# A change to a kernel

A Trainium2 kernel in raw Bass. Each change is traced through the code before it is run; then its result is given, and at the end why.

## The inputs

From the reference program:

~~~python
D_MODEL = 2048
BATCH = 1
SEQ = 512
DEPTH = 1
DEC_BATCH = 8
DEC_SEQ = 8
PAST_LEN = 1024
PAGE_SIZE = 128
MIX_WIDTH = D_MODEL
GLA_WIDTH = MIX_WIDTH // 2
SWA_WIDTH = MIX_WIDTH - GLA_WIDTH
GLA_HEADS = 4
GLA_DK = (GLA_WIDTH // 2) // GLA_HEADS
GLA_DV = GLA_WIDTH // GLA_HEADS
GLA_GATE_RANK = 16
GLA_TAU = 16.0
GLA_CHUNK = 64
SWA_HEAD_DIM = 64
SWA_HEADS = SWA_WIDTH // SWA_HEAD_DIM
SWA_KV_HEADS = 2
SWA_GROUP = SWA_HEADS // SWA_KV_HEADS
WINDOW = 128
SWA_BLOCK = WINDOW
ROPE_THETA = 10000.0
PEER_N_KEYS = 128
PEER_EXPERTS = PEER_N_KEYS * PEER_N_KEYS
PEER_HEADS = 8
PEER_QDIM = 128
PEER_HALF = PEER_QDIM // 2
PEER_TOPK = 16
PEER_TOKEN_BLOCK = 128
EPS = 1e-6
NEG_INF = -1e30
PROJ_SPLITS = (GLA_HEADS * GLA_DK,
               GLA_HEADS * GLA_DK,
               GLA_WIDTH,
               GLA_WIDTH,
               GLA_GATE_RANK,
               SWA_WIDTH,
               SWA_KV_HEADS * SWA_HEAD_DIM,
               SWA_KV_HEADS * SWA_HEAD_DIM)
def setup_inputs(seed: int = 0) -> dict:
    key = jax.random.key(seed)
    ks = jax.random.split(key, 20)
    f = jnp.float32
    n = lambda i, shape, scale: jax.random.normal(ks[i], shape, f) * scale
    win_c = min(WINDOW, PAST_LEN)
    return {
        'x_prompt': n(0, (BATCH, SEQ, D_MODEL), 1.0),
        'x_sample': n(1, (DEC_BATCH, DEC_SEQ, D_MODEL), 1.0),
        'state_gla': n(2, (DEPTH, DEC_BATCH, GLA_HEADS, GLA_DK, GLA_DV), 0.5),
        'cache_win_k': n(3, (DEPTH, DEC_BATCH, win_c, SWA_KV_HEADS, SWA_HEAD_DIM), 1.0),
        'cache_win_v': n(4, (DEPTH, DEC_BATCH, win_c, SWA_KV_HEADS, SWA_HEAD_DIM), 1.0),
        'g_attn': 1.0 + n(5, (DEPTH, D_MODEL), 0.02),
        'w_in': n(6, (DEPTH, D_MODEL, PROJ_WIDTH), D_MODEL ** -0.5),
        'w_gate_up': n(7, (DEPTH, GLA_GATE_RANK, GLA_HEADS * GLA_DK), GLA_GATE_RANK ** -0.5),
        'b_gate': n(8, (DEPTH, GLA_HEADS * GLA_DK), 0.1),
        'g_gla_out': 1.0 + n(9, (DEPTH, GLA_DV), 0.02),
        'attn_sinks': n(10, (DEPTH, SWA_HEADS), 0.5),
        'w_out': n(11, (DEPTH, MIX_WIDTH, D_MODEL), MIX_WIDTH ** -0.5),
        'g_ffn': 1.0 + n(12, (DEPTH, D_MODEL), 0.02),
        'w_peer_q': n(13, (DEPTH, D_MODEL, PEER_HEADS * PEER_QDIM), D_MODEL ** -0.5),
        'peer_sub_keys': n(14, (DEPTH, PEER_HEADS, 2, PEER_N_KEYS, PEER_HALF), PEER_HALF ** -0.5),
        'peer_u': n(15, (DEPTH, PEER_EXPERTS, D_MODEL), D_MODEL ** -0.5),
        'peer_v': n(16, (DEPTH, PEER_EXPERTS, D_MODEL), PEER_HEADS ** -0.5),
        'g_final': 1.0 + n(17, (D_MODEL,), 0.02),
    }
def setup_inputs(seed=0):
    import zlib
    import numpy as np
    out = dict(_drawn_inputs(seed))
    spreads = {}
    factors = {'g_gla_out': 3.362, 'attn_sinks': 7.112, 'g_final': 7.967, 'g_ffn': 3.727}
    for name, (base, spread) in spreads.items():
        noise = np.random.default_rng([zlib.crc32(name.encode()), seed]).standard_normal(out[name].shape)
        drawn = base * np.exp(spread * noise) if base else spread * noise
        out[name] = __import__('jax').numpy.asarray(drawn.astype(out[name].dtype))
    for name, factor in factors.items():
        out[name] = (out[name] * factor).astype(out[name].dtype)
    return out
~~~

## The kernel

This version passes the check below. Parts that the changes do not touch are left out, as marked.

~~~python
from contextlib import ExitStack
import concourse.bass as bass
from concourse import mybir
ALU = mybir.AluOpType
ACT = mybir.ActivationFunctionType
AX_X = mybir.AxisListType.X
F32 = mybir.dt.float32
F32R = mybir.dt.float32r
U32 = mybir.dt.uint32
P = 128
D = 2048
KC = D // P
SEQ = 512
DEC_BATCH, DEC_SEQ = 8, 8
# ... lines 15 to 17 left out
TILES = 5
STRIDE = (TOKENS - P) // (TILES - 1)
W_IN_SLICES = 14
HALF = TOKENS // 2
HI, LO = 0, 1
# ... lines 23 to 27 left out
SWA_HEADS, HD, KV = 16, 64, 2
PAIRS = SWA_HEADS // 2
WINDOW = 128
# ... lines 31 to 39 left out
PROJ = SV0 + KV * HD
N_KEYS = 128
PHEADS = 8
TOPK = 16
# ... lines 44 to 47 left out
def stage(nc):
    ctx = ExitStack()
    sems = []
    def clear():
        nc.clear_and_free_semaphores(sems)
        nc.all_engine_barrier()
    ctx.callback(clear)
    def sb(name, shape, dt=F32):
        return ctx.enter_context(nc.sbuf_tensor(name, shape, dt))
    def sem(name):
        sems.append(nc.alloc_semaphore(name))
        return sems[-1]
    return ctx, sb, sem
# ... lines 61 to 71 left out
def product(pe, out, stationary, moving):
    for k in range(KC):
        for n, (a, b) in enumerate(PASSES):
            last = pe.matmul(out, stationary(a, k), moving(b, k), start=(k == 0 and n == 0),
                             stop=(k == KC - 1 and n == len(PASSES) - 1))
    return last
def norm_transpose(nc, c, name, src, gain, weights, first):
    ctx, sb, sem = stage(nc)
    with ctx:
        rows = sb(name + "_rows", [P, 2, D])
# ... lines 82 to 86 left out
        summed, meaned, rooted, inverted = (sem(name + "_" + s) for s in ("summed", "meaned", "rooted", "inverted"))
        scaled_ready, turned, moved, rounded, split = (
            sem(name + "_" + s) for s in ("scaled_ready", "turned", "moved", "rounded", "split"))
        first_here, first_rounded, first_split = (sem(name + "_first_" + s) for s in ("here", "rounded", "split"))
        const_here = sem(name + "_const_here")
        consts = [(c.ident, c.d.ident), (c.g_attn, c.d.g_attn), (c.g_ffn, c.d.g_ffn)]
        block = ctx.enter_context(nc.Block())
        raw, hi, lo = first
        @block.gpsimd
        def _(pool):
            pool.wait_ge(loaded[0], 16)
            pool.sem_inc(c.held, 1)
            pool.dma_start(raw[:, :, :], weights[0]).then_inc(first_here, 16)
            with pool.Fori(0, TILES - 1) as i:
                pool.wait_ge(first_rounded, i + 1)
                pool.sem_inc(c.held, 1)
                at = slice(None), bass.ds(i * 4, 4), slice(None)
                pool.tensor_tensor(lo[at], raw[at], hi[at].bitcast(F32), ALU.subtract).then_inc(first_split, 1)
        @block.sync
        def _(sp):
            def load(i, s, more):
                sp.wait_ge(scaled_ready, i + 1)
                sp.sem_inc(c.held, 1)
                sp.dma_start(rows[:, s, :], src[bass.ds(i * STRIDE, P), :]).then_inc(loaded[s], 16)
            each_tile(sp, load)
# ... lines 112 to 183 left out
    ctx, sb, sem = stage(nc)
    with ctx:
        slices, cols = weights.shape[0], weights.shape[3]
        raw = [first[0], sb(name + "_raw", [P, KC, cols])]
        w = [[first[1 + part], sb(name + tag, [P, KC, cols], F32R)] for part, tag in ((HI, "_hi"), (LO, "_lo"))]
        out = sb(name + "_out", [P, TILES, cols])
        raw_here = [sem(f"{name}_raw_here{s}") for s in range(2)]
        rounded, split = sem(name + "_rounded"), sem(name + "_split")
        stored, out_free = [[sem(f"{name}_{x}{t}") for t in range(TILES)] for x in ("stored", "out_free")]
        summed, moved = sem(name + "_summed"), sem(name + "_moved")
        block = ctx.enter_context(nc.Block())
        @block.sync
        def _(sp):
            def load(n, s, more):
                if more:
                    sp.wait_ge(split, n + 1)
                    sp.sem_inc(c.held, 1)
                    sp.dma_start(raw[1 - s][:, :, :], weights[bass.ds(n + 1, 1)].rearrange("a p k n -> (a p) k n")).then_inc(raw_here[1 - s], 16)
            in_pairs(sp, slices, load)
# ... lines 203 to 215 left out
        def _(act):
            def hi(n, s, more):
                if more:
                    act.wait_ge(raw_here[1 - s], n * 8 + (16 - 8 * s))
                    act.wait_ge(summed, n * TILES + 2 * TILES)
                    act.activation(w[HI][1 - s][:, :, :], raw[1 - s][:, :, :], ACT.Copy).then_inc(rounded, 1)
            in_pairs(act, slices, hi)
# ... lines 223 to 251 left out
    ctx, sb, sem = stage(nc)
    with ctx:
        raw = sb("mh_raw", [P, 2, KC, P])
# ... lines 255 to 262 left out
        rounded, split, summed, moved = sem("mh_rounded"), sem("mh_split"), sem("mh_summed"), sem("mh_moved")
        squared, tallied, cleared, whole = sem("mh_squared"), sem("mh_tallied"), sem("mh_cleared"), sem("mh_whole")
        meaned, rooted, inverted, scaled = sem("mh_meaned"), sem("mh_rooted"), sem("mh_inverted"), sem("mh_scaled")
        hi_ready, lo_ready, lo_too = sem("mh_hi_ready"), sem("mh_lo_ready"), sem("mh_lo_too")
        block = ctx.enter_context(nc.Block())
        first_here, first_rounded, first_split = (sem("mh_first_" + s) for s in ("here", "rounded", "split"))
        first_raw, first_hi, first_lo = first
# ... lines 270 to 275 left out
        def _(sp):
            def load(n, s, more):
                sp.wait_ge(split, n + 1)
                sp.sem_inc(c.held, 1)
                sp.dma_start(raw[:, s], c.d.w_out[bass.ds(n, 1)].rearrange("a p k n -> (a p) k n")).then_inc(here[s], 16)
                sp.sem_inc(c.held, 1)
                sp.dma_start(h_t[:, bass.ds(n, 1), :], c.d.x_t[:, bass.ds(n, 1), :]).then_inc(here[s], 16)
            in_pairs(sp, KC, load)
            sp.dma_start(first_raw[:, :, :], next_weights[0]).then_inc(first_here, 16)
# ... lines 285 to 315 left out
            def step(n, s, more):
                if more:
                    lo(n + 1, 1 - s)
                pool.wait_ge(squared, n + 1)
                pool.wait_ge(tallied, n + 2)
                pool.sem_inc(c.held, 1)
                pool.tensor_tensor(squares, squares, square[:, s, :], ALU.add).then_inc(tallied, 1)
# ... lines 323 to 332 left out
            def step(n, s, more):
                dve.wait_ge(here[s], n * 16 + 16 * (2 - s))
                for half in range(2):
                    dve.wait_ge(summed, n * 2 + (4 + half + 1))
                    dve.sem_inc(c.held, 1)
                    columns = h_t[:, bass.ds(n, 1), half * HALF:(half + 1) * HALF]
                    dve.tensor_tensor(columns, c.bank[:, 2 * s + half, 0:HALF].unsqueeze(1), columns, ALU.add).then_inc(moved, 1)
# ... lines 340 to 367 left out
            def step(n, s, more):
                pe.wait_ge(split, n + 3)
                for half in range(2):
                    pe.wait_ge(moved, n * 2 + (half + 1))
                    product(pe, c.bank[:, 2 * s + half, 0:HALF], lambda part, k: w[part][:, s, k, :],
                            lambda part, k: c.act[part][:, k, half * HALF:(half + 1) * HALF]).then_inc(summed, 1)
# ... lines 374 to 380 left out
def attend(nc, c, kind):
# ... lines 382 to 384 left out
    CL = GLA_CHUNK if prompt else DEC_SEQ
# ... lines 386 to 388 left out
    ctx, sb_, sem_ = stage(nc)
    per = {}
    def sb(name, shape, dt=F32):
        return sb_(kind + "_" + name, shape, dt)
    def sem(name, n=1):
        s = sem_(kind + "_" + name)
        per[id(s)] = n
        return s
    with ctx:
# ... lines 398 to 450 left out
        const_here = sem("const_here")
# ... lines 452 to 475 left out
        kept, stored = sem("kept", 3), sem("stored")
        new_here = sem("new_here", 32 * NB)
        old_here = sem("old_here", 16 * 5)
        first_ready = sem("first_ready")
        k2_ready = sem("k2_ready", NB)
        block = ctx.enter_context(nc.Block())
        b0, b2, b3, b7 = (c.bank[:, n, :] for n in (0, 2, 3, 7))
        def wait(eng, s, i, n=None):
# ... lines 484 to 543 left out
            def load(t, dst, src, here, first, end):
                at = bass.ds(t * P, P) if prompt else slice(SEQ, TOKENS)
                sp.sem_inc(c.held, 1)
                sp.dma_start(dst[0:T, first:end], src[at, first:end]).then_inc(here, 16)
# ... lines 548 to 893 left out
        def _(pe):
# ... lines 895 to 903 left out
            def linear_attention(i):
# ... lines 905 to 921 left out
                if prompt:
                    for n, bank in ((0, 4), (1, 0)):
                        rows = slice(n * CL, (n + 1) * CL)
# ... lines 925 to 958 left out
            def scores_of_keys(i):
# ... lines 960 to 967 left out
                if prompt:
# ... lines 969 to 974 left out
                    for h in range(SWA_HEADS):
# ... lines 976 to 978 left out
                        rows = slice(par * HD, (par + 1) * HD)
# ... lines 980 to 983 left out
                else:
# ... lines 985 to 998 left out
                    for b in range(NB):
                        n = b // 2
                        wait(pe, k_t_ready, i, b + 1)
                        for g in range(KV):
                            for par in range(2):
                                rows = slice(par * HD, (par + 1) * HD)
# ... lines 1005 to 1052 left out
            def body(i):
# ... lines 1054 to 1060 left out
                else:
                    linear_attention(i)
                    turn_linear(i)
                    scores_of_keys(i)
# ... lines 1065 to 1075 stand in the diff
        @block.sync
        def _(sp):
            def load(h, s, more):
                if more:
                    sp.wait_ge(split, h + 1)
                    sp.sem_inc(c.held, 1)
                    sp.dma_start(raw[1 - s][:, :, :], c.d.w_peer_q[bass.ds(h + 1, 1)].rearrange("a p k n -> (a p) k n")).then_inc(raw_here[1 - s], 16)
            in_pairs(sp, PHEADS, load)
        @block.scalar
        def _(act):
            def hi(h, s, more):
                if more:
                    act.wait_ge(raw_here[1 - s], h * 8 + (16 - 8 * s))
                    act.wait_ge(summed, h * 2 + 4)
                    act.activation(w[HI][1 - s][:, :, :], raw[1 - s][:, :, :], ACT.Copy).then_inc(rounded, 1)
            in_pairs(act, PHEADS, hi)
        @block.gpsimd
        def _(pool):
            def lo(h, s, more):
                if more:
                    pool.wait_ge(rounded, h + 1)
                    pool.tensor_tensor(w[LO][1 - s][:, :, :], raw[1 - s][:, :, :], w[HI][1 - s][:, :, :].bitcast(F32),
                                       ALU.subtract).then_inc(split, 1)
            in_pairs(pool, PHEADS, lo)
# ... lines 1100 to 1111 left out
        def _(pe):
            def products(h, s, more):
                pe.wait_ge(split, h + 2)
                for n in range(2):
                    pe.wait_ge(moved, h * 2 + (n + 1))
                    product(pe, c.bank[:, 2 * s + n, 0:HALF], lambda part, k: w[part][s][:, k, :],
                            lambda part, k: c.act[part][:, k, n * HALF:(n + 1) * HALF]).then_inc(summed, 1)
            pe.sem_inc(summed, 4)
            in_pairs(pe, PHEADS, products)
SPARSE = 2 * P
AHEAD = -(-N_KEYS * SPARSE // TOKENS)
# ... lines 1123 to 1145 stand in the diff
        rank = sb("rt_rank", [P, 2, SEL], U32)
        rankf = sb("rt_rankf", [P, 2, SEL])
        rank16 = sb("rt_rank16", [P, TOPK])
        number = sb("rt_number", [P, N_KEYS])
# ... lines 1150 to 1160 stand in the diff
        compared, summed, gated, tallied = (
            sem("rt_" + x) for x in ("compared", "summed", "gated", "tallied"))
# ... lines 1163 to 1203 stand in the diff
                act.wait_ge(scored, i + 1)
                act.activation(query[:, :, :], c.query_t[:, :, ROUTE_TILES[i]:ROUTE_TILES[i] + P], ACT.Copy).then_inc(query_ready, 1)
# ... lines 1206 to 1212 stand in the diff
            def u_hi(r, s, h):
                act.wait_ge(raw_here[s], r * 8 + 8 * (2 - s))
# ... lines 1215 to 1240 stand in the diff
                    scores(i + 1)
# ... lines 1242 to 1249 stand in the diff
                for h in range(2):
# ... lines 1251 to 1264 stand in the diff
            def steps(instructions):
                for make in instructions:
# ... lines 1267 to 1341 left out
            def keep(d):
                at = ROUTE_TILES[SPARSE_TILES + d] - SPARSE
                dve.wait_ge(turned, d + 1)
                dve.tensor_copy(c.picks_t[:, :, at:at + P],
# ... lines 1346 to 1352 stand in the diff
            dve.tensor_tensor(own[:, :], c.ident[:, :], number[:, :], ALU.mult).then_inc(token_ready, 1)
# ... lines 1354 to 1358 left out
            def turn(i):
# ... lines 1360 to 1364 left out
                if i < SPARSE_TILES:
                    addresses(i)
                else:
                    keep(i - SPARSE_TILES)
            pick_keys(0)
# ... lines 1370 to 1375 stand in the diff
                pe.wait_ge(query_ready, i + 1)
                pe.wait_ge(score_ready, i + 1)
                for h in range(PHEADS):
                    for half in range(2):
                        rows = slice(64 * half, 64 * half + 64)
# ... lines 1381 to 1384 left out
            def turn_picks(i):
                pe.wait_ge(gated, i + 1)
                pe.wait_ge(tallied, i * 2 + 2)
                if i > SPARSE_TILES:
                    pe.wait_ge(moved, i - SPARSE_TILES)
# ... lines 1390 to 1404 stand in the diff
            pe.sem_inc(hot_ready, 2)
            scores(0)
            rows(pe, 0, EARLY_ROWS, row)
# ... lines 1408 to 1511 stand in the diff
        fetched = sb("fetched", [P, 2, D])
        total = sb("total", [P, D])
        at = sb("at", [P, 2, 2 * FETCH], U32)
        hot_s = sb("hot_s", [P, FETCH])
        coef_s = sb("coef_s", [P, FETCH])
        u_here, v_here, fetched_here = [[sem(f"{x}_here{s}") for s in range(2)] for x in ("u", "v", "fetched")]
        g_here, hot_s_here, at_ready = sem("g_here"), sem("hot_s_here"), sem("at_ready")
        u_rounded, u_split, v_rounded, v_split = sem("u_rounded"), sem("u_split"), sem("v_rounded"), sem("v_split")
        dotted, hot_ready, weighed = sem("dotted"), sem("hot_ready"), sem("weighed")
# ... lines 1521 to 1523 left out
        block = ctx.enter_context(nc.Block())
        row_elements = sparse_hot(c).unsqueeze(1)
        def v_slot(part, s):
            return c.act[part][:, 8 * s:8 * s + 8, 0:SPARSE]
        def v_chunk(part, s, r, m):
            return c.act[part][:, 8 * s + 2 * r + m // 2, m % 2 * P:m % 2 * P + P]
        @block.sync
# ... lines 1531 to 1537 stand in the diff
                    "(r e) d -> e r d", e=P)).then_inc(v_here[s], 16)
            def load_gates(n):
# ... lines 1540 to 1551 stand in the diff
            load_gates(2)
            for n in range(6, 8):
                sp.wait_ge(u_split, n - 1)
                load_u(n, n % 2)
# ... lines 1556 to 1575 left out
        def _(pool):
# ... lines 1577 to 1602 left out
            def store(i):
                pool.wait_ge(taken, (i + 1) * SEL + 2)
                pool.dma_start(c.d.proj[i * P:(i + 1) * P, 0:D], total[:, :]).then_inc(total_stored, 16)
# ... lines 1606 to 1614 left out
            store(1)
            pool.wait_ge(total_stored, 32)
        @block.scalar
        def _(act):
# ... lines 1619 to 1625 stand in the diff
                act.activation(v_slot(HI, s), raw_v[:, s].rearrange("e r (a d) -> e (r a) d", d=SPARSE), ACT.Copy).then_inc(v_rounded, 1)
            def gelu(n, r):
                act.wait_ge(dotted, n + 3)
                act.activation(hot[:, r, :], c.bank[:, r % 2, 0:DENSE], ACT.Gelu).then_inc(hot_ready, 1)
            def coef_hi(b):
# ... lines 1631 to 1640 stand in the diff
            coef_hi(0)
            def turn(b, last):
                for q in range(ROWS):
                    if last < 2:
                        if q == 0:
                            act.wait_ge(coef_split, b + 1)
                        gelu(b * ROWS + (q + 4), q)
# ... lines 1648 to 1654 stand in the diff
                turn(b, 0)
            turn(BLOCKS - 2, 1)
            turn(BLOCKS - 1, 2)
        @block.vector
# ... lines 1659 to 1665 stand in the diff
                                  v_slot(HI, s).bitcast(F32), ALU.subtract).then_inc(v_split, 1)
            def weigh(n, r, loads):
                dve.wait_ge(hot_ready, n + 1)
                dve.wait_ge(g_here, loads)
                x = hot[:, r, :].rearrange("p (g t) -> p g t", t=GROUP)
                dve.tensor_tensor(x, x, gates[:, :, r % 2, :], ALU.mult).then_inc(weighed, 1)
# ... lines 1672 to 1686 left out
            def add(b, q, m):
                dve.wait_ge(mixed, b * (ROWS * CHUNKS) + (q * CHUNKS + m + 1 + CHUNKS))
                y = c.y_t[:, q * CHUNKS + m, :]
                dve.tensor_tensor(y, y, c.bank[:, 4 + m, 0:DENSE], ALU.add).then_inc(added, 1)
# ... lines 1691 to 1693 left out
            dve.sem_inc(coef_s_ready, 1)
# ... lines 1695 to 1702 stand in the diff
            weigh(3, 3, 32)
# ... lines 1704 to 1733 left out
        def _(pe):
            def dots(n, s, reused=True):
# ... lines 1736 to 1742 stand in the diff
                for m in range(CHUNKS):
                    pe.wait_ge(added, b * (ROWS * CHUNKS) + (q * CHUNKS + m + 1))
                    for r in range(ROWS):
                        for n, (a, z) in enumerate(PASSES):
                            last = pe.matmul(c.bank[:, 4 + m, 0:DENSE], v_chunk(a, q % 2, r, m), coef[z][:, r, :],
# ... lines 1748 to 1761 left out
def finish(nc, c):
    ctx, sb, sem = stage(nc)
    with ctx:
        h = sb("fi_h", [P, 2, KC, P])
        rows = sb("fi_rows", [P, SPARSE_TILES, D])
# ... lines 1767 to 1771 left out
        summed, meaned, rooted, inverted, scaled = (sem("fi_" + s) for s in ("summed", "meaned", "rooted", "inverted", "scaled"))
        h_here, stored = [[sem(f"fi_{x}{s}") for s in range(2)] for x in ("h_here", "stored")]
        block = ctx.enter_context(nc.Block())
# ... lines 1775 to 1779 left out
        def _(sp):
            sp.dma_start(rows[:, :, :], c.d.proj[0:SPARSE, 0:D].rearrange("(i p) d -> p i d", p=P)).then_inc(rows_here, 16)
            for i, at in enumerate(ROUTE_TILES):
                if i >= 2:
                    sp.wait_ge(turned, i - 1)
                sp.dma_start(h[:, i % 2], c.d.h_t[:, :, at:at + P]).then_inc(h_here[i % 2], 16)
        @block.gpsimd
        def _(pool):
            for i, at in enumerate(ROUTE_TILES):
                pool.wait_ge(scaled, i + 1)
                skip = ROUTE_TILES[i - 1] + P - at if i else 0
                pool.dma_start(c.d.y[at + skip:at + P, :], out[skip:P, i % 2, :]).then_inc(stored[i % 2], 16)
            for s in range(2):
                pool.wait_ge(stored[s], 16 * ((TILES + 1 - s) // 2))
# ... lines 1794 to 1846 left out
def build(nc, d):
    c = Chip()
    c.d = d
    with ExitStack() as ctx:
        c.bank = ctx.enter_context(nc.psum_tensor("bank", [P, 8, 512], F32))
# ... lines 1852 to 1855 left out
        c.held = ctx.enter_context(nc.semaphore("held"))
        c.table = ctx.enter_context(nc.sbuf_tensor("table", [P, SPARSE_TILES * BATCHES + 1, 2 * FETCH], U32))
        c.gate_s = ctx.enter_context(nc.sbuf_tensor("gate_s", [P, SPARSE_TILES * BATCHES, FETCH], F32))
        with ExitStack() as projection:
            first = [projection.enter_context(nc.sbuf_tensor("slice_" + name, [P, KC, PROJ // W_IN_SLICES], dt))
                     for name, dt in (("raw", F32), ("hi", F32R), ("lo", F32R))]
            norm_transpose(nc, c, "norm1", d.x, c.g_attn, d.w_in, first)
# ... lines 1863 to 1879 stand in the diff
    s, t = np.arange(T)[:, None], np.arange(T)[None, :]
# ... lines 1881 to 1893 left out
def _masks():
# ... lines 1895 to 1898 left out
    first = np.where(s >= WINDOW, later, masked)
# ... lines 1900 to 1902 left out
def kernel(**inputs):
# ... lines 1904 to 1915 left out
    def rows(v):
        return put(np.broadcast_to(v.reshape(1, -1), (P, v.size)))
    tri_p, suf_p, ind_p, inside_p, _ = _chunk_arrays(P, GLA_CHUNK)
    tri_s, suf_s, ind_s, inside_s, own = _chunk_arrays(SAMPLES, DEC_SEQ)
    first, later, sample = _masks()
    sinks = a["attn_sinks"][0]
    by_row = sinks.reshape(KV, PAIRS // KV, 2).transpose(0, 2, 1).reshape(-1)
    arrays = {
# ... lines 1924 to 1943 left out
    arrays = {k: put(v) for k, v in arrays.items()}
# ... lines 1945 to 1974 left out
~~~

## The check

Each version is built for the chip and then run in the instruction-level simulator with its race detector on. The run must end, and the outputs must be finite and agree with the reference within bounds. A version can fail by a data race, a semaphore race, a deadlock, NaN or inf, wrong values, a read of memory that it has not written, or a refusal by the build. The simulator fills memory that was never written with NaN and refuses most reads of bytes that still belong to an earlier tile.

## Change 1, to the kernel above

~~~diff
--- before.py
+++ after.py
@@ -1065,11 +1065,10 @@
                     turn_probs(i)
                 mix(i)
             loop(pe, body)
-def expert_queries(nc, c, first):
+def expert_queries(nc, c, slots):
     ctx, sb, sem = stage(nc)
     with ctx:
-        raw = [first[0], sb("pq_raw", [P, KC, P])]
-        w = [[first[1 + part], sb("pq" + tag, [P, KC, P], F32R)] for part, tag in ((HI, "_hi"), (LO, "_lo"))]
+        raw, w = [slot[0] for slot in slots], [[slot[1 + part] for slot in slots] for part in (HI, LO)]
         raw_here = [sem(f"pq_raw_here{s}") for s in range(2)]
         rounded, split, summed, moved = sem("pq_rounded"), sem("pq_split"), sem("pq_summed"), sem("pq_moved")
         block = ctx.enter_context(nc.Block())
@@ -1123,23 +1122,36 @@
 DENSE = TOKENS - SPARSE
 SPARSE_TILES = SPARSE // P
 ROUTE_TILES = (0, P, 2 * P, 3 * P, TOKENS - P)
-EARLY_ROWS = 12
-TILE_ROWS = 16
+EARLY_ROWS = 8
+TILE_ROWS = 12
 FETCH = 8
 BATCHES = SEL // FETCH
+GROUP = 64
+GROUPS = DENSE // GROUP
+STEP = 8
+GROUP_STEPS = GROUP // STEP
+GROUP_ROWS = 12
+LATE = EARLY_ROWS + TILES * TILE_ROWS
+FIRST_ROWS = 2
 def sparse_hot(c):
     return c.d.hot.rearrange("r e t -> (r e t)")[0:N_KEYS * P * SPARSE]
-def route(nc, c, slot0):
+def route(nc, c, raw, u):
     ctx, sb, sem = stage(nc)
     HP = 2 * PHEADS
     with ctx:
-        query = sb("rt_query", [P, PHEADS, P])
-        keys = sb("rt_keys", [P, PHEADS, N_KEYS])
-        score = sb("rt_score", [P, HP, N_KEYS])
+        space = sb("rt_space", [P, N_KEYS * GROUP])
+        out = space[:, :].rearrange("p (i t) -> p i t", t=GROUP)
+        query, keys = (space[:, n * PHEADS * P:(n + 1) * PHEADS * P].rearrange("p (h n) -> p h n", n=P) for n in range(2))
+        score, pair, hit = (space[:, n * HP * P:(n + 1) * HP * P] for n in range(1, 4))
+        score = score.rearrange("p (s n) -> p s n", n=N_KEYS)
+        pair = pair.rearrange("p (h n) -> p h n", h=PHEADS)
+        hits = [x.rearrange("p h (a b) -> p h a b", b=TOPK) for x in (pair, hit.rearrange("p (h n) -> p h n", h=PHEADS))]
+        second = c.query_t[:, :, :].rearrange("p h t -> p (h t)")[:, 0:2 * STEP * N_KEYS].rearrange(
+            "p (s t n) -> p s t n", s=2, t=STEP)
+        first = sb("rt_first", [P, 2, STEP, N_KEYS])
         top = sb("rt_top", [P, HP, TOPK])
         top_at = sb("rt_top_at", [P, HP, TOPK], U32)
         top_atf = sb("rt_top_atf", [P, 2, HP, TOPK])
-        pair = sb("rt_pair", [P, PHEADS, TOPK * TOPK])
         best = sb("rt_best", [P, PHEADS, TOPK])
         best_at = sb("rt_best_at", [P, PHEADS, TOPK], U32)
         weight = sb("rt_weight", [P, 2, PHEADS, TOPK])
@@ -1150,11 +1162,8 @@
         own = sb("rt_own", [P, N_KEYS])
         token = sb("rt_token", [P, SPARSE_TILES])
         expert = sb("rt_expert", [P, 2, SEL])
-        hits = [pair[:, :, :].rearrange("p h (a b) -> p h a b", b=TOPK), sb("rt_hit", [P, PHEADS, TOPK, TOPK])[:, :, :, :]]
         picks = sb("rt_picks", [P, 3, SEL])
         total = sb("rt_total", [P, 2, PHEADS])
-        raw = [slot0[0], sb("rt_raw", [P, KC, P])]
-        u = [[slot0[1 + part], sb("rt_u" + tag, [P, KC, P], F32R)] for part, tag in ((HI, "_hi"), (LO, "_lo"))]
         hot = sb("rt_hot", [P, 2, SPARSE])
         const_here, query_ready, scored, score_ready = sem("rt_const"), sem("rt_query_ready"), sem("rt_scored"), sem("rt_score_ready")
         found, shifted, exped = sem("rt_found"), sem("rt_shifted"), sem("rt_exped")
@@ -1163,41 +1172,54 @@
         turned, moved, tabled, token_ready = (sem("rt_" + x) for x in ("turned", "moved", "tabled", "token_ready"))
         keyed = sem("rt_keyed")
         raw_here, hot_stored = [[sem(f"rt_{x}{s}") for s in range(2)] for x in ("raw_here", "hot_stored")]
-        u_rounded, u_split, dotted, hot_ready = (
-            sem("rt_" + x) for x in ("u_rounded", "u_split", "dotted", "hot_ready"))
+        u_rounded, u_split_pool, u_split_dve, dotted, hot_ready = (
+            sem("rt_" + x) for x in ("u_rounded", "u_split_pool", "u_split_dve", "dotted", "hot_ready"))
+        first_ready, second_ready, arrayed, arrays_moved, gates_stored = (
+            sem("rt_" + x) for x in ("first_ready", "second_ready", "arrayed", "arrays_moved", "gates_stored"))
         block = ctx.enter_context(nc.Block())
         four = [P, PHEADS, TOPK, TOPK]
         halves = [slice(h * (KC // 2), (h + 1) * (KC // 2)) for h in range(2)]
         stored_hot = sparse_hot(c).rearrange("(r e t) -> r e t", e=P, t=SPARSE)
-        late = EARLY_ROWS + TILES * TILE_ROWS
-        def rows(eng, first, end, row):
-            with eng.Fori(first // 2, end // 2) as i:
-                for s in range(2):
-                    row(i * 2 + s, s, True)
-        def last_rows(eng, row):
-            rows(eng, late, N_KEYS - 2, row)
-            for s in range(2):
-                row(N_KEYS - 2 + s, s, False)
-        def rows_of(eng, i, row):
+        def rows(eng, begin, end, row):
+            with eng.Fori(begin // 4, end // 4) as i:
+                for s in range(4):
+                    row(i * 4 + s, s % 2)
+        def tile_rows(eng, i, row):
             rows(eng, EARLY_ROWS + i * TILE_ROWS, EARLY_ROWS + (i + 1) * TILE_ROWS, row)
+        def group_rows(eng, row):
+            with eng.Fori(0, GROUPS - 1) as g:
+                for j in range(GROUP_ROWS):
+                    row(g, j, g * GROUP_ROWS + (LATE + j), j % 2, False)
+            for j in range(GROUP_ROWS):
+                row(GROUPS - 1, j, N_KEYS - GROUP_ROWS + j, j % 2, True)
         @block.sync
         def _(sp):
-            def load(r, s):
-                sp.wait_ge(u_split, r * 2 + 2)
+            def load(row, r, s):
                 sp.sem_inc(c.held, 1)
-                sp.dma_start(raw[s][:, :, :], c.d.u_t[bass.ds(r, 1)].rearrange("a p k e -> (a p) k e")).then_inc(raw_here[s], 16)
-            def row(r, s, more):
-                if more:
-                    load(r + 2, s)
-            sp.dma_start(keys[:, :, :], c.d.sub_keys).then_inc(const_here, 16)
+                sp.dma_start(raw[s][:, :, :], c.d.u_t[bass.ds(row, 1)].rearrange("a p k e -> (a p) k e")).then_inc(raw_here[s], 16)
+            def row(r, s):
+                sp.wait_ge(u_split_pool, r * 2 + 6)
+                load(r + 2, r + 2, s)
+            def group_row(g, j, r, s, last):
+                sp.wait_ge(u_split_dve, r * 2 + (6 - 2 * LATE))
+                if last and j >= GROUP_ROWS - 2:
+                    load(r + 2 - N_KEYS, r + 2, s)
+                else:
+                    load(r + 2, r + 2, s)
+                if j == GROUP_STEPS:
+                    sp.wait_ge(arrays_moved, g * GROUP_STEPS + (GROUP_STEPS + 2))
+                    sp.sem_inc(c.held, 1)
+                    sp.dma_start(c.d.gates[bass.ds(g, 1)].rearrange("a j i t -> (a j) i t"), out).then_inc(gates_stored, 16)
+            sp.dma_start(keys, c.d.sub_keys).then_inc(const_here, 16)
             sp.dma_start(rank16[:, :], c.d.rank16).then_inc(const_here, 16)
             sp.dma_start(number[:, :], c.d.number).then_inc(const_here, 16)
-            load(0, 0)
-            load(1, 1)
-            rows(sp, 0, late, row)
-            last_rows(sp, row)
+            load(0, 0, 0)
+            load(1, 1, 1)
+            rows(sp, 0, LATE, row)
+            group_rows(sp, group_row)
             for s in range(2):
                 sp.wait_ge(hot_stored[s], 8 * N_KEYS + 16)
+            sp.wait_ge(gates_stored, 16 * GROUPS + 16)
         @block.scalar
         def _(act):
             def queries(i):
@@ -1206,7 +1228,7 @@
             def scores(i):
                 act.wait_ge(scored, i + 2)
                 act.wait_ge(keyed, i + 1)
-                act.activation(score[:, :, :], c.bank[:, 0:4, :].rearrange("p b (s n) -> p (b s) n", n=N_KEYS), ACT.Copy).then_inc(score_ready, 1)
+                act.activation(score, c.bank[:, 0:4, :].rearrange("p b (s n) -> p (b s) n", n=N_KEYS), ACT.Copy).then_inc(score_ready, 1)
             def exps(i):
                 act.wait_ge(shifted, i + 3)
                 act.activation(weight[:, i % 2, :, :], weight[:, i % 2, :, :], ACT.Exp).then_inc(exped, 1)
@@ -1215,26 +1237,36 @@
                 act.wait_ge(dotted, r * 2 + (h + 1))
                 act.sem_inc(c.held, 1)
                 act.activation(u[HI][s][:, halves[h], :], raw[s][:, halves[h], :], ACT.Copy).then_inc(u_rounded, 1)
-            def row(r, s, more):
-                if more:
-                    u_hi(r + 2, s, 0)
+            def row(r, s):
+                u_hi(r + 2, s, 0)
                 act.wait_ge(hot_stored[s], r * 8 + 8 * (2 - s))
                 act.wait_ge(dotted, r * 2 + 6)
                 act.sem_inc(c.held, 1)
                 act.activation(hot[:, s, :], c.bank[:, 5 + s, 0:SPARSE], ACT.Gelu).then_inc(hot_ready, 1)
-                if more:
-                    u_hi(r + 2, s, 1)
+                u_hi(r + 2, s, 1)
                 act.wait_ge(hot_ready, r + 3)
                 act.sem_inc(c.held, 1)
                 act.dma_start(stored_hot[bass.ds(r, 1)].rearrange("a e t -> (a e) t"), hot[:, s, :]).then_inc(hot_stored[s], 16)
+            def move_arrays(g, q):
+                if q == 0:
+                    act.wait_ge(gates_stored, g * 16 + 16)
+                act.wait_ge(arrayed, g * GROUP_STEPS + (q + 3))
+                act.sem_inc(c.held, 1)
+                b = 2 * (q % 2)
+                act.activation(out[:, :, q * STEP:(q + 1) * STEP],
+                               c.bank[:, b:b + 2, :].rearrange("p b (t i) -> p i (b t)", i=N_KEYS), ACT.Copy).then_inc(arrays_moved, 1)
+            def group_row(g, j, r, s, last):
+                if 1 <= j <= GROUP_STEPS:
+                    move_arrays(g, j - 1)
+                row(r, s)
             act.sem_inc(score_ready, 1)
             queries(0)
-            u_hi(0, 0, 0)
-            u_hi(0, 0, 1)
+            for n in range(2):
+                u_hi(0, 0, n)
             scores(0)
             queries(1)
-            u_hi(1, 1, 0)
-            u_hi(1, 1, 1)
+            for n in range(2):
+                u_hi(1, 1, n)
             rows(act, 0, EARLY_ROWS, row)
             for i in range(TILES):
                 if i < TILES - 1:
@@ -1242,8 +1274,8 @@
                 exps(i)
                 if i < TILES - 2:
                     queries(i + 2)
-                rows_of(act, i, row)
-            last_rows(act, row)
+                tile_rows(act, i, row)
+            group_rows(act, group_row)
         @block.gpsimd
         def _(pool):
             def u_lo(r, s):
@@ -1251,14 +1283,17 @@
                     pool.wait_ge(u_rounded, r * 2 + (h + 1))
                     pool.sem_inc(c.held, 1)
                     at = slice(None), halves[h], slice(None)
-                    pool.tensor_tensor(u[LO][s][at], raw[s][at], u[HI][s][at].bitcast(F32), ALU.subtract).then_inc(u_split, 1)
-            def row(r, s, more):
-                if more:
-                    u_lo(r + 2, s)
-            u_lo(0, 0)
-            u_lo(1, 1)
-            rows(pool, 0, late, row)
-            last_rows(pool, row)
+                    pool.tensor_tensor(u[LO][s][at], raw[s][at], u[HI][s][at].bitcast(F32), ALU.subtract).then_inc(u_split_pool, 1)
+            rows(pool, 0, LATE, u_lo)
+            for n in range(GROUPS * GROUP_STEPS):
+                if n % (P // STEP) == 0:
+                    pool.wait_ge(moved, min(n // (P // STEP) + 1, TILES - SPARSE_TILES))
+                pool.wait_ge(arrayed, n + 1)
+                for t in range(STEP):
+                    at = n * STEP + t
+                    last = pool.tensor_scalar(first[:, n % 2, t, :], number[:, :], c.picks_t[:, 0, at:at + 1], c.picks_t[:, 2, at:at + 1],
+                                              ALU.is_equal, ALU.mult)
+                last.then_inc(first_ready, 1)
         @block.vector
         def _(dve):
             n_steps = [0]
@@ -1346,7 +1381,11 @@
                                 c.bank[:, 4, 0:3 * P].rearrange("p (a t) -> p a t", a=3)).then_inc(moved, 1)
             dve.sem_inc(shifted, 2)
             dve.sem_inc(keyed, 1)
-            dve.sem_inc(u_split, 4)
+            dve.sem_inc(u_split_pool, 4)
+            dve.sem_inc(u_split_dve, 4)
+            dve.sem_inc(arrayed, 2)
+            dve.sem_inc(arrays_moved, 2)
+            dve.sem_inc(gates_stored, 16)
             for s in range(2):
                 dve.sem_inc(hot_stored[s], 16)
             dve.wait_ge(const_here, 48)
@@ -1370,6 +1409,25 @@
             pick_sums(0)
             for i in range(TILES):
                 turn(i)
+            def u_lo(r, s):
+                for h in range(2):
+                    dve.wait_ge(u_rounded, r * 2 + (h + 1))
+                    dve.sem_inc(c.held, 1)
+                    at = slice(None), halves[h], slice(None)
+                    dve.tensor_tensor(u[LO][s][at], raw[s][at], u[HI][s][at].bitcast(F32), ALU.subtract).then_inc(u_split_dve, 1)
+            wide = [P, STEP, N_KEYS]
+            def group_row(g, j, r, s, last):
+                u_lo(r, s)
+                if j < GROUP_STEPS:
+                    dve.wait_ge(arrayed, g * GROUP_STEPS + (j + 1))
+                    dve.sem_inc(c.held, 1)
+                    dve.tensor_tensor(second[:, j % 2], number[:, :].unsqueeze(1).broadcast_to(wide),
+                                      c.picks_t[:, 1, bass.ds(g * GROUP + j * STEP, STEP)].unsqueeze(2).broadcast_to(wide),
+                                      ALU.is_equal).then_inc(second_ready, 1)
+            dve.wait_ge(moved, TILES - SPARSE_TILES)
+            group_rows(dve, group_row)
+            for n in range(FIRST_ROWS):
+                u_lo(N_KEYS + n, n)
         @block.tensor
         def _(pe):
             def scores(i):
@@ -1390,15 +1448,27 @@
                 for n in range(3):
                     last = pe.transpose(c.bank[:, 4, n * P:(n + 1) * P], picks[:, n, :], c.ident[:, :])
                 last.then_inc(turned, 1)
-            def row(r, s, more):
+            def dots(r, s, split, before):
                 pe.wait_ge(hot_ready, r + 1)
                 for h in range(2):
-                    pe.wait_ge(u_split, r * 2 + (h + 5))
+                    pe.wait_ge(split, r * 2 + (h + 5 - 2 * before))
                     for k in range(KC)[halves[h]]:
                         for n, (a, b) in enumerate(PASSES):
                             last = pe.matmul(c.bank[:, 5 + s, 0:SPARSE], u[a][s][:, k, :], c.act[b][:, k, 0:SPARSE],
                                              start=(k == 0 and n == 0), stop=(k == KC - 1 and n == len(PASSES) - 1))
                     last.then_inc(dotted, 1)
+            def row(r, s):
+                dots(r, s, u_split_pool, 0)
+            def group_row(g, j, r, s, final):
+                dots(r, s, u_split_dve, LATE)
+                if j < GROUP_STEPS:
+                    pe.wait_ge(second_ready, g * GROUP_STEPS + (j + 1))
+                    pe.wait_ge(first_ready, g * GROUP_STEPS + (j + 1))
+                    pe.wait_ge(arrays_moved, g * GROUP_STEPS + (j + 1))
+                    for t in range(STEP):
+                        last = pe.matmul(c.bank[:, j % 2 * 2 + t // 4, t % 4 * P:(t % 4 + 1) * P], second[:, j % 2, t, :], first[:, j % 2, t, :],
+                                         start=True, stop=True)
+                    last.then_inc(arrayed, 1)
             pe.wait_ge(const_here, 48)
             pe.sem_inc(scored, 1)
             pe.sem_inc(dotted, 4)
@@ -1408,104 +1478,19 @@
             for i in range(TILES):
                 if i < TILES - 1:
                     scores(i + 1)
-                rows_of(pe, i, row)
+                tile_rows(pe, i, row)
                 if i >= SPARSE_TILES:
                     turn_picks(i)
-            last_rows(pe, row)
-GROUP = 64
-GROUPS = DENSE // GROUP
-STEP = 8
-ROW_SLOTS = 4
-def gate_arrays(nc, c):
-    ctx, sb, sem = stage(nc)
-    GROUP_STEPS = GROUP // STEP
-    with ctx:
-        number = sb("ga_number", [P, N_KEYS])
-        second = c.query_t[:, :, :].rearrange("p h t -> p (h t)")[:, 0:ROW_SLOTS * STEP * N_KEYS].rearrange(
-            "p (s t n) -> p s t n", s=ROW_SLOTS, t=STEP)
-        first = sb("ga_first", [P, ROW_SLOTS, STEP, N_KEYS])
-        out = sb("ga_out", [P, 2, N_KEYS, GROUP])
-        number_here, summed, moved = sem("ga_number_here"), sem("ga_summed"), sem("ga_moved")
-        first_there, second_ready, first_ready = sem("ga_first_there"), sem("ga_second_ready"), sem("ga_first_ready")
-        stored, slot_free = [sem(f"ga_stored{s}") for s in range(2)], sem("ga_slot_free")
-        block = ctx.enter_context(nc.Block())
-        wide = [P, STEP, N_KEYS]
-        def each_step(eng, step):
-            with eng.Fori(0, DENSE // (ROW_SLOTS * STEP)) as i:
-                for s in range(ROW_SLOTS):
-                    step(i * ROW_SLOTS + s, s)
-        def of_tokens(which, n):
-            return c.picks_t[:, which, bass.ds(n * STEP, STEP)].unsqueeze(2).broadcast_to(wide)
-        @block.sync
-        def _(sp):
-            sp.dma_start(number[:, :], c.d.number).then_inc(number_here, 16)
-            def store(g, s):
-                sp.wait_ge(moved, g * GROUP_STEPS + (GROUP_STEPS + 2))
-                sp.sem_inc(c.held, 1)
-                sp.dma_start(c.d.gates[bass.ds(g, 1)].rearrange("a j i t -> (a j) i t"), out[:, s, :, :]).then_inc(stored[s], 16)
-                sp.wait_ge(stored[s], g * 8 + 8 * (2 - s))
-                sp.sem_inc(slot_free, 1)
-            with sp.Fori(0, GROUPS // 2) as i:
-                for s in range(2):
-                    store(i * 2 + s, s)
-            if GROUPS % 2:
-                store(GROUPS - 1, 0)
-        @block.vector
-        def _(dve):
-            def rows(n, s):
-                dve.wait_ge(summed, n + 1)
-                dve.sem_inc(c.held, 1)
-                every = number[:, :].unsqueeze(1).broadcast_to(wide)
-                dve.tensor_tensor(first[:, s], every, of_tokens(0, n), ALU.is_equal).then_inc(first_there, 1)
-                dve.tensor_tensor(second[:, s], every, of_tokens(1, n), ALU.is_equal).then_inc(second_ready, 1)
-            dve.wait_ge(number_here, 16)
-            each_step(dve, rows)
-        @block.gpsimd
-        def _(pool):
-            def gate(n, s):
-                pool.wait_ge(first_there, n + 1)
-                pool.sem_inc(c.held, 1)
-                pool.tensor_tensor(first[:, s], first[:, s], of_tokens(2, n), ALU.mult).then_inc(first_ready, 1)
-            each_step(pool, gate)
-        @block.tensor
-        def _(pe):
-            def arrays(n, s):
-                pe.wait_ge(second_ready, n + 1)
-                pe.wait_ge(first_ready, n + 1)
-                pe.wait_ge(moved, n + 1)
-                for t in range(STEP):
-                    last = pe.matmul(c.bank[:, s % 2 * 2 + t // 4, t % 4 * P:(t % 4 + 1) * P], second[:, s, t, :], first[:, s, t, :],
-                                     start=True, stop=True)
-                last.then_inc(summed, 1)
-            pe.sem_inc(summed, ROW_SLOTS)
-            each_step(pe, arrays)
-        @block.scalar
-        def _(act):
-            act.sem_inc(moved, 2)
-            act.sem_inc(slot_free, 2)
-            def group(g, s):
-                act.wait_ge(slot_free, g + 1)
-                for q in range(GROUP_STEPS):
-                    act.wait_ge(summed, g * GROUP_STEPS + (q + 1 + ROW_SLOTS))
-                    b = 2 * (q % 2)
-                    act.activation(out[:, s, :, q * STEP:(q + 1) * STEP],
-                                   c.bank[:, b:b + 2, :].rearrange("p b (t i) -> p i (b t)", i=N_KEYS), ACT.Copy).then_inc(moved, 1)
-            with act.Fori(0, GROUPS // 2) as i:
-                for s in range(2):
-                    group(i * 2 + s, s)
-            if GROUPS % 2:
-                group(GROUPS - 1, 0)
+            group_rows(pe, group_row)
 ROWS = 4
 BLOCKS = N_KEYS // ROWS
 COLS = D // ROWS
 CHUNKS = COLS // P
 SPARSE_BLOCKS = BLOCKS // SPARSE_TILES
-def experts(nc, c):
+def experts(nc, c, raw_u, u):
     ctx, sb, sem = stage(nc)
     with ctx:
-        raw_u = sb("raw_u", [P, 2, KC, P])
         raw_v = sb("raw_v", [P, 2, ROWS, COLS])
-        u = [sb("u" + part, [P, 2, KC, P], F32R) for part in ("_hi", "_lo")]
         gates = sb("gates", [P, GROUPS, 2, GROUP])
         hot = sb("hot", [P, ROWS, DENSE])
         coef = [sb("coef" + part, [P, ROWS, DENSE], F32R) for part in ("_hi", "_lo")]
@@ -1531,7 +1516,7 @@
         def _(sp):
             def load_u(n, s):
                 sp.sem_inc(c.held, 1)
-                sp.dma_start(raw_u[:, s], c.d.u_t[bass.ds(n, 1)].rearrange("a p k e -> (a p) k e")).then_inc(u_here[s], 16)
+                sp.dma_start(raw_u[s][:, :, :], c.d.u_t[bass.ds(n, 1)].rearrange("a p k e -> (a p) k e")).then_inc(u_here[s], 16)
             def load_v(b, q, s):
                 sp.sem_inc(c.held, 1)
                 sp.dma_start(raw_v[:, s], c.d.v[bass.ds(b * (ROWS * P), ROWS * P), q * COLS:(q + 1) * COLS].rearrange(
@@ -1540,12 +1525,12 @@
                 sp.sem_inc(c.held, 1)
                 sp.dma_start(gates[:, :, :, :].rearrange("j g i t -> j g (i t)"),
                              c.d.gates[:, :, bass.ds(n, 2), :].rearrange("g j i t -> j g (i t)")).then_inc(g_here, 16)
-            load_u(0, 0)
-            load_u(1, 1)
+            for n in range(2, 4):
+                load_u(n, n % 2)
             load_gates(0)
             load_v(0, 0, 0)
             load_v(0, 1, 1)
-            for n in range(2, 6):
+            for n in range(4, 6):
                 sp.wait_ge(u_split, n - 1)
                 load_u(n, n % 2)
             sp.wait_ge(weighed, 2)
@@ -1619,7 +1604,7 @@
             def u_hi(n, s, uses):
                 act.wait_ge(u_here[s], uses)
                 act.wait_ge(dotted, n + 1)
-                act.activation(u[HI][:, s], raw_u[:, s], ACT.Copy).then_inc(u_rounded, 1)
+                act.activation(u[HI][s][:, :, :], raw_u[s][:, :, :], ACT.Copy).then_inc(u_rounded, 1)
             def v_hi(n, s, uses):
                 act.wait_ge(v_here[s], uses)
                 act.wait_ge(mixed, n * CHUNKS)
@@ -1631,10 +1616,9 @@
                 act.wait_ge(weighed, b * ROWS + ROWS)
                 act.wait_ge(mixed, b * (ROWS * CHUNKS) + CHUNKS)
                 act.activation(coef[HI][:, :, :], hot[:, :, :], ACT.Copy).then_inc(coef_rounded, 1)
-            u_hi(0, 0, 16)
-            u_hi(1, 1, 16)
+            act.sem_inc(u_rounded, FIRST_ROWS)
             for n in range(4):
-                u_hi(n + 2, n % 2, 16 * (n // 2 + 2))
+                u_hi(n + 2, n % 2, 16 * (n // 2 + 1))
                 gelu(n, n)
             act.wait_ge(v_here[0], 16)
             act.activation(v_slot(HI, 0), raw_v[:, 0].rearrange("e r (a d) -> e (r a) d", d=SPARSE), ACT.Copy).then_inc(v_rounded, 1)
@@ -1648,7 +1632,7 @@
                     if not (last == 2 and q == 3):
                         v_hi(b * ROWS + (q + 1), (q + 1) % 2, b * 32 + (16 * ((q + 1) // 2) + 16))
                     if not (last == 2 or (last == 1 and q >= 2)):
-                        u_hi(b * ROWS + (q + 6), q % 2, b * 32 + (16 * ((q + 6) // 2) + 16))
+                        u_hi(b * ROWS + (q + 6), q % 2, b * 32 + 16 * ((q + 6) // 2))
                 if last < 2:
                     coef_hi(b + 1)
             with act.Fori(0, BLOCKS - 2) as b:
@@ -1659,7 +1643,7 @@
         def _(dve):
             def u_lo(n, s):
                 dve.wait_ge(u_rounded, n + 1)
-                dve.tensor_tensor(u[LO][:, s], raw_u[:, s], u[HI][:, s].bitcast(F32), ALU.subtract).then_inc(u_split, 1)
+                dve.tensor_tensor(u[LO][s][:, :, :], raw_u[s][:, :, :], u[HI][s][:, :, :].bitcast(F32), ALU.subtract).then_inc(u_split, 1)
             def v_lo(n, s):
                 dve.wait_ge(v_rounded, n + 1)
                 dve.tensor_tensor(v_slot(LO, s), raw_v[:, s].rearrange("e r (a d) -> e (r a) d", d=SPARSE),
@@ -1695,8 +1679,8 @@
             dve.sem_inc(dotted, 2)
             dve.memset(c.y_t[:, :, :], 0.0).then_inc(cleared, 1)
             dve.memset(total[:, :], 0.0).then_inc(cleared, 1)
-            for n in range(3):
-                u_lo(n, n % 2)
+            dve.sem_inc(u_split, FIRST_ROWS)
+            u_lo(2, 0)
             for n in range(3):
                 weigh(n, n, 16 * (n // 2) + 16)
                 u_lo(n + 3, (n + 3) % 2)
@@ -1736,7 +1720,7 @@
                 pe.wait_ge(u_split, n + 1)
                 if reused:
                     pe.wait_ge(hot_ready, n - 1)
-                product(pe, c.bank[:, s, 0:DENSE], lambda part, k: u[part][:, s, k, :],
+                product(pe, c.bank[:, s, 0:DENSE], lambda part, k: u[part][s][:, k, :],
                         lambda part, k: c.act[part][:, k, SPARSE:TOKENS]).then_inc(dotted, 1)
             def outputs(b, q):
                 pe.wait_ge(v_split, b * ROWS + (q + 1))
@@ -1863,17 +1847,19 @@
             project(nc, c, "proj", d.w_in, first, d.proj)
         attend(nc, c, "prompt")
         attend(nc, c, "sample")
+        slots = [[ctx.enter_context(nc.sbuf_tensor("first_" + name, [P, KC, P], dt))
+                  for name, dt in (("raw", F32), ("hi", F32R), ("lo", F32R))]]
+        merge_heads(nc, c, d.w_peer_q, slots[0])
+        slots.append([ctx.enter_context(nc.sbuf_tensor("other_" + name, [P, KC, P], dt))
+                      for name, dt in (("raw", F32), ("hi", F32R), ("lo", F32R))])
+        raw, u = [slot[0] for slot in slots], [[slot[1 + part] for slot in slots] for part in (HI, LO)]
         with ExitStack() as routing:
-            first = [routing.enter_context(nc.sbuf_tensor("first_" + name, [P, KC, P], dt))
-                     for name, dt in (("raw", F32), ("hi", F32R), ("lo", F32R))]
-            merge_heads(nc, c, d.w_peer_q, first)
             c.query_t = routing.enter_context(nc.sbuf_tensor("query_t", [P, PHEADS, TOKENS], F32))
-            expert_queries(nc, c, first)
+            expert_queries(nc, c, slots)
             c.picks_t = routing.enter_context(nc.sbuf_tensor("picks_t", [P, 3, DENSE], F32))
-            route(nc, c, first)
-            gate_arrays(nc, c)
+            route(nc, c, raw, u)
         c.y_t = ctx.enter_context(nc.sbuf_tensor("y_t", [P, KC, DENSE], F32))
-        experts(nc, c)
+        experts(nc, c, raw, u)
         finish(nc, c)
 def _chunk_arrays(T, CL):
     import numpy as np
~~~

### Trace

1. Hunks in order.
- `expert_queries`: takes `slots`; `raw`, `w` come from them.
- Constants: EARLY_ROWS 8, TILE_ROWS 12, GROUP_ROWS 12, LATE, FIRST_ROWS 2.
- `route` buffers: `rt_space` holds query, keys, score, pair, hit and later `out`; `second` aliases `c.query_t`; `first` is new.
- `route` semaphores: `u_split_pool`, `u_split_dve`, `first_ready`, `second_ready`, `arrayed`, `arrays_moved`, `gates_stored`.
- `route` sync: loads through row 127, then rows 0 and 1 again, plus gate stores.
- Scalar: `move_arrays`. Pool: splits to row 67, then `first`. Vector: splits from row 68, `second`. Tensor: array matmuls in banks 0 to 3.
- `gate_arrays` is removed.
- `experts`: inherits raw/u with rows 0 and 1 already split; counts shift.
- `build`: slots now live to the end.

2. Row coverage. TOKENS = 576, DENSE = 320, GROUPS = 5. `rows` runs four rows a trip: 0..2 early, 2..5 for tile 0, up to 17 for tile 4, so LATE = 68. `group_rows` covers 68 + 5·12 = 128. Row 68 is even, so `j % 2` is the parity of r. Every row is taken once.

3. Split counts. `u_split_pool` starts at 4, and `u_lo(r)` brings it to 2r+6; sync waits `r * 2 + 6`. Row 67 gives 140 on both sides. `u_split_dve` starts at 4; row 68 waits 136-130 = 6, reached by `u_lo(68)`. Row 127 waits 124 = 4+120. PE waits `2r+h+5-136`, which is 5 and 6 at row 68. The counts agree.

4. Does Vector's first split collide with Pool's last? `u_lo(68,0)` writes LO[0], last read by dots(66). It waits `u_rounded` 137, whose activation waited `dotted` 137 = 4+132+1, the first half of row 66. Pool's write for row 66 precedes those dots. The hand-over is ordered, half by half.

5. Tail loads. At r = 126 and 127, `load(r + 2 - N_KEYS, r + 2, s)` reads rows 0 and 1. `u_hi(128,0)` waits `raw_here[0]` 1040 = 65·16, the 65th load of slot 0; slot 1 for row 129 likewise needs 1032+8 = 1040. `dotted` 257 is the first half of row 126. Scalar ends at `u_rounded` 260, which Vector's `u_lo(129,1)` waits for.

6. `rt_space` layout in elements: query 0..1024, keys ..2048, score ..4096, pair ..6144, hit ..8192. They are disjoint. Can `out` overwrite them too early? `move_arrays(0,0)` waits `arrayed` 3: dve's 2 plus PE step 0. Step 0 waits `second_ready` 1, issued after `dve.wait_ge(moved, TILES - SPARSE_TILES)`. The third `moved` needs the picks of tile 4, hence its scores and hits. PE's own reads of query and keys came earlier on PE, whose matmuls complete in order. The chain closes it.

7. `second` over `query_t`: 2·8·128 = 2048 of 4608 elements. The last reader, `queries(4)`, feeds the scores of tile 4, ahead of `moved` 3. Both slots are reused after `arrayed >= n+1`, which is PE step n-2 done (2+n-1).

8. `picks_t` overlap. `keep(1)` writes columns 128..255 and `keep(2)` writes 192..319. Pool at n = 16 waits only `moved` 2, then reads 192..255 at n = 24..31. Can `keep(2)` race with that? `pool.wait_ge(arrayed, n + 1)` for n ≥ 2 requires PE step 0 or later, which follows `moved` 3. Only n = 0 and 1 can run beside `keep(2)`, and they read columns 0..15, disjoint from it. This near miss is closed by `arrayed`, not by `moved`.

9. Pool operands. `tensor_scalar` takes `number`, two fp32 `[P,1]` scalars of one dtype, all SBUF, and gives (key == pick0)·gate, the value of the removed is_equal then mult. `number` is present, since `moved` follows dve's `const_here` 48. Eight writes precede one increment. The Trainium skill's GPSIMD page makes each Q7 strict FIFO and completion wait for drained writes on all cores; these are elementwise on each core's own partitions. The eighth completion therefore covers the seven before it.

10. PSUM. Step n uses banks 0,1 or 2,3 by parity. PE waits `arrays_moved` n+1 = move n-2 done (2+n-1). Scalar reads the other pair meanwhile. Dots use banks 5 and 6, and `keep` used bank 4 earlier. The old score read of banks 0:4 precedes via the chain of step 6. No shared bank is open.

11. Gate store. `arrays_moved` 8g+10 is all eight moves of group g. The next group's q = 0 waits 16g+16: group 1 needs 32, dve's 16 plus the first store. The end waits 96 = 16+80. `dve.sem_inc(gates_stored, 16)` precedes any store, as the store depends on `second_ready`.

12. Deadlock? In row j, Scalar first waits PE step j-1, which follows dots(r-1). Those need the split of r-1, from `u_hi(r-1)` in Scalar row r-3. PE step j-1 needs `second` j-1, which needs step j-3. Sync loads r+2 before its store wait at j = 8. Pool after row 67 needs only `moved` and `arrayed`. Every edge goes back in time, the last group included.

13. Removed waits. `gate_arrays` had its own number load, store waits and slot waits; `const_here`, the final 96 and `gates_stored` replace them. Vector's last split increments have no waiter; `keep`'s last `moved` had none in the passing code either, and lies before the same stage end.

14. `experts`. `u_split` and `u_rounded` start at 2. Row 2 waits `u_here[0]` 16, its first load, and `dotted` 3 = 2 + dots(0). Loading row 4 waits `u_split` 3, after `u_lo(2,0)`. Block 0, q = 0 is row 6: third load of slot 0, 48 = 16·3; q = 2 gives 64. A middle block adds 32 for two loads per slot. PE's dots(0) and dots(1) use rows written under the same `u[part][s]` buffers in `route`.

15. Space in bytes. `route` over the base: slots 49152, query_t and picks_t 22272, space 32768, first 8192, printed small buffers about 13960, total about 126344. `experts` over the same base: slots 49152, y_t 20480, printed buffers about 59072, total about 128704, equal to its old size, which fitted. `route` stays below it by some 2.3 KB; a few lines of both are not printed.

16. Weighing. No fault was met. The riskiest accesses are Pool's reads of `picks_t` beside `keep(2)`, closed by `pool.wait_ge(arrayed, n + 1)`, and `out` over the score space, closed by `dve.wait_ge(moved, TILES - SPARSE_TILES)`. What remains is the builder's view of Pool's `tensor_scalar` and the unprinted lines. The forecast is a pass.

Verdict before the run: it passes the check (chance of passing: 83 in 100).

### Result

The version passed the check. It also gave the right result on a Trainium2 chip.

## Why change 1 passed

A near version failed with a data race:

~~~text
RaceCondition: Single-core race (core 0)
WRITE(first_raw) without proper synchronization with prior op WRITE(first_raw) that updates rt_raw_here0 to 16, but this WRITE only waited on rt_raw_here0 >= 0 since its last clear or decrement (14 increments before that are not counted). Both are SDMA packets (numbered per (queue, engine) ring, over the whole run, in the order their producers registered them): prior is packets on HWDGE queue of SP (qSPDynamicHW) engines 0,1,2,3,4,5,6,7,8,9,10,11,12,13,14,15 (#113 on engine 0); current is packets on HWDGE queue of SP (qSPDynamicHW) engines 0,1,2,3,4,5,6,7,8,9,10,11,12,13,14,15 (#115 on engine  [cut]
[cut]
~~~

From that version to this one:

~~~diff
--- before.py
+++ after.py
@@ -1199,8 +1199,8 @@
                 sp.dma_start(raw[s][:, :, :], c.d.u_t[bass.ds(row, 1)].rearrange("a p k e -> (a p) k e")).then_inc(raw_here[s], 16)
             def row(r, s):
-                sp.wait_ge(u_split_pool, r * 2 + 2)
+                sp.wait_ge(u_split_pool, r * 2 + 6)
                 load(r + 2, r + 2, s)
             def group_row(g, j, r, s, last):
-                sp.wait_ge(u_split_dve, r * 2 + (2 - 2 * LATE))
+                sp.wait_ge(u_split_dve, r * 2 + (6 - 2 * LATE))
                 if last and j >= GROUP_ROWS - 2:
                     load(r + 2 - N_KEYS, r + 2, s)
~~~

The change moves the wait for a free raw slot out of `load` into `row`, where r is the row in use and the load fetches r+2. `dve.sem_inc(u_split_pool, 4)` starts the count at 4 and each split adds 2, so row r is fully split at 2r+6. `sp.wait_ge(u_split_pool, r * 2 + 6)` waits for exactly that before row r+2 overwrites `raw[s]`. The group rows do the same: row 68 waits `u_split_dve` for 6, which is 4 plus its own two halves. The old `load` waited `r * 2 + 2` with r the loaded row, so for r+2 it was the same number.

The near version kept +2 with the new meaning of r. At r = 0 it waits for 2, already met by the starting 4, so the load of row 2 may be issued while row 0 is still landing in `raw[0]`. The message fits: two writes to `first_raw`, the prior one raising `rt_raw_here0` to 16, the current one having waited only for 0. The pair is likely the loads of rows 0 and 2. Two DMA writes to the same bytes on one queue are not ordered by it; the DMA skill page says so, and the message shows the checker demands a wait. Whether the chip corrupts data there: not run.

The trace in hindsight. The forecast was right. Step 3 decided it: `u_lo(r)` brings the count to 2r+6, sync waits for 2r+6, and row 68's 6 and row 127's 124 recount correctly. It closed the real risk, though step 16 ranked `picks_t` and `out` as riskier.

One source is wrong in step 9: "GPSIMD page makes each Q7 strict FIFO". The TensorE page states that; the GPSIMD page gives the completion rule. The conclusion stands.

The pass settles the build's acceptance of Pool's `tensor_scalar`, and the space sum of step 15, which rested partly on left-out lines. The correct chip result is separate evidence for this version's output there.

To carry over. When a slot-reuse wait moves from the load, indexed by the loaded row, to the loop body, indexed by the current row, recompute its constant with the semaphore's starting value included, and, where the first trip's load overwrites a slot already loaded, check that the first trip is not met by that starting value alone.
